# A change to a kernel

A Trainium2 kernel in Tile for eight cores. Each change is traced through the code before it is run; then its result is given, and at the end why.

## The inputs

From the reference program:

~~~python
D_MODEL = 1024
BATCH = 1
SEQ = 2048
DEPTH = 1
D_MIX = 2 * D_MODEL
M_WIDTH = D_MIX // 2
M_HEADS = 4
M_HD = M_WIDTH // M_HEADS
M_CHUNK = 64
CONV_K = 4
A_WIDTH = D_MIX - M_WIDTH
A_HEADS = 8
A_VHD = A_WIDTH // A_HEADS
A_QKD = A_VHD // 2
Q_BLOCK = 128
N_BUCKETS = 32
MAX_DIST = 128
EPS = 1e-6
SPLIT_SIZES = (M_WIDTH, M_WIDTH, M_WIDTH, M_WIDTH, M_WIDTH, M_HEADS, M_HEADS,
               A_WIDTH, A_WIDTH, A_WIDTH, A_WIDTH)
D_IN = 5 * M_WIDTH + 2 * M_HEADS + 4 * A_WIDTH
kernel_name = "hymba_mlstm_diffattn_hybrid"
_drawn_inputs = setup_float32
def setup_float32(seed: int = 0) -> dict:
    key = jax.random.key(0)
    ks = jax.random.split(key, 20)
    f32 = jnp.float32
    nrm = lambda k, s: jax.random.normal(k, s, f32)
    return {
        "x": nrm(ks[0], (BATCH, SEQ, D_MODEL)),
        "c": nrm(ks[1], (BATCH, D_MODEL)),
        "norm_w": 1.0 + 0.02 * nrm(ks[2], (DEPTH, D_MODEL)),
        "w_ada": 0.3 * D_MODEL ** -0.5 * nrm(ks[3], (DEPTH, D_MODEL, 3 * D_MODEL)),
        "b_ada": 0.01 * nrm(ks[4], (DEPTH, 3 * D_MODEL)),
        "w_in": D_MODEL ** -0.5 * nrm(ks[5], (DEPTH, D_MODEL, D_IN)),
        "b_i": 0.1 * nrm(ks[6], (DEPTH, M_HEADS)),
        "b_f": jnp.linspace(3.0, 6.0, M_HEADS, dtype=f32)[None, :] + 0.1 * nrm(ks[7], (DEPTH, M_HEADS)),
        "conv_q_w": CONV_K ** -0.5 * nrm(ks[8], (DEPTH, CONV_K, M_WIDTH)),
        "conv_k_w": CONV_K ** -0.5 * nrm(ks[9], (DEPTH, CONV_K, M_WIDTH)),
        "m_norm_w": 1.0 + 0.02 * nrm(ks[10], (DEPTH, M_WIDTH)),
        "lambda_q1": 0.1 * nrm(ks[11], (DEPTH, A_QKD)),
        "lambda_k1": 0.1 * nrm(ks[12], (DEPTH, A_QKD)),
        "lambda_q2": 0.1 * nrm(ks[13], (DEPTH, A_QKD)),
        "lambda_k2": 0.1 * nrm(ks[14], (DEPTH, A_QKD)),
        "a_norm_w": 1.0 + 0.02 * nrm(ks[15], (DEPTH, A_VHD)),
        "rel_bias": 0.5 * nrm(ks[16], (N_BUCKETS, A_HEADS)),
        "w_out": D_MIX ** -0.5 * nrm(ks[17], (DEPTH, D_MIX, D_MODEL)),
        "final_norm_w": 1.0 + 0.02 * nrm(ks[18], (D_MODEL,)),
    }
def setup_float32(seed=0):
    import zlib
    import numpy as np
    out = dict(_drawn_inputs(seed))
    spreads = {}
    factors = {'norm_w': 8.0,
     'b_ada': 8.0,
     'b_i': 200.0,
     'b_f': 2.739,
     'conv_q_w': 4.28,
     'conv_k_w': 4.174,
     'm_norm_w': 150.683,
     'lambda_q1': 6.966,
     'lambda_k1': 8.0,
     'lambda_q2': 8.0,
     'lambda_k2': 8.0,
     'a_norm_w': 120.134,
     'rel_bias': 5.043,
     'final_norm_w': 25.344}
    for name, (base, spread) in spreads.items():
        noise = np.random.default_rng([zlib.crc32(name.encode()), seed]).standard_normal(out[name].shape)
        drawn = base * np.exp(spread * noise) if base else spread * noise
        out[name] = __import__('jax').numpy.asarray(drawn.astype(out[name].dtype))
    for name, factor in factors.items():
        out[name] = (out[name] * factor).astype(out[name].dtype)
    return out
def setup_inputs():
    return {k: jnp.asarray(v).astype(jnp.bfloat16) for k, v in setup_float32(0).items()}
~~~

## The kernel

This version passes the check below.

~~~python
import numpy as np
import ml_dtypes
import concourse.bass as bass
from concourse import mybir
from concourse.kernels.custom_comms.mesh import tile_mesh_allgather_device, tile_mesh_alltoall_device
F32 = mybir.dt.float32
BF = mybir.dt.bfloat16
FH = mybir.dt.float16
AF = mybir.ActivationFunctionType
ALU = mybir.AluOpType
AX = mybir.AxisListType
G8 = [list(range(8))]
LN64 = float(np.log(64.0))
def input_shard_spec():
    c8 = ("core_a", "core_b", "hbm")
    h4 = ("core_a", "core_b")
    return {
        "w_ada": (None, None, c8),
        "b_ada": (None, c8),
        "b_i": (None, h4),
        "b_f": (None, h4),
        "conv_q_w": (None, None, h4),
        "conv_k_w": (None, None, h4),
        "rel_bias": (None, c8),
    }
def _consts():
    ident = np.eye(128, dtype=np.float32)
    tri = np.triu(np.ones((128, 128), np.float32))
    anti = np.ascontiguousarray(ident[::-1])
    mask = np.where(tri > 0, 0.0, -1e30).astype(np.float32)
    n = np.arange(383) - 127
    nn = np.maximum(n, 1).astype(np.float32)
    large = 16 + (np.log(nn / 16.0) / np.log(8.0) * 16).astype(np.int32)
    bucket = np.where(n < 16, np.maximum(n, 0), np.minimum(large, 31))
    oh = np.zeros((33, 383), np.float32)
    for i in range(383):
        if n[i] < 0:
            oh[32, i] = -60000.0
        else:
            oh[bucket[i], i] += 1.0
            oh[31, i] -= 1.0
    pm = np.zeros((8, 128, 8), np.float32)
    for p in range(8):
        for r in range(8):
            if r // 2 == p // 2:
                pm[p, :, r] = 0.5
    return ident, tri, anti, mask, np.ascontiguousarray(oh[:, ::-1]), pm
def kernel(tc, ins, outs):
    nc = tc.nc
    out = outs[0]
    ident_n, tri_n, anti_n, mask_n, oh_n, pm_n = _consts()
    c_f32 = nc.inline_tensor(np.concatenate([ident_n, tri_n], 1), name="c_f32")
    c_bf = nc.inline_tensor(np.concatenate([ident_n, mask_n], 1).astype(ml_dtypes.bfloat16), name="c_bf")
    c_fh = nc.inline_tensor(np.concatenate([ident_n, anti_n], 1).astype(np.float16), name="c_fh")
    c_oh = nc.inline_tensor(oh_n, name="c_oh")
    c_pm = nc.inline_tensor(pm_n, name="c_pm")
    val_d = nc.dram_tensor("val_d", [383], FH, kind="Internal")
    x = ins["x"][0]
    w_in = ins["w_in"][0].rearrange("(k p) n -> p k n", p=128)
    pid = nc.sync.partition_id()
    hid = pid // 2
    from contextlib import ExitStack
    with ExitStack() as es:
        OV = es.enter_context(tc.tile_pool(name="over", bufs=1))
        P = es.enter_context(tc.tile_pool(name="keep", bufs=1))
        R = es.enter_context(tc.tile_pool(name="rot", bufs=2))
        PS = es.enter_context(tc.tile_pool(name="ps", bufs=2, space=bass.MemoryType.PSUM))
        K = 1024
        RB = 56 * K
        RC = 88 * K
        def ov(shape, dt, name, off):
            return OV.tile(shape, dt, name=name, offset=off)
        def sbk():
            return PS.tile([128, 512], F32, name="sbk", tag="sbk", bufs=4)
        def mid():
            return PS.tile([128, 512], F32, name="mid", tag="mid")
        def sm():
            return PS.tile([128, 512], F32, name="sm", tag="sm")
        rows = P.tile([16, 128], BF, name="rows")
        nc.sync.dma_start(out=rows[0:8, :], in_=ins["c"][0].rearrange("(k p) -> k p", p=128))
        nc.sync.dma_start(out=rows[8:16, :], in_=ins["norm_w"][0].rearrange("(k p) -> k p", p=128))
        cf = P.tile([128, 256], F32, name="cf")
        nc.scalar.dma_start(out=cf[:], in_=c_f32[:, :])
        identf, tri = cf[:, 0:128], cf[:, 128:256]
        xo = ov([128, 2, 1024], BF, "xo", RC)
        nc.sync.dma_start(out=xo[:], in_=x[bass.ds(pid * 256, 256), :].rearrange("(a p) d -> p a d", p=128))
        wada = ov([128, 8, 384], BF, "wada", RC + 4 * K)
        nc.sync.dma_start(out=wada[:], in_=ins["w_ada"][0].rearrange("(k p) n -> p k n", p=128))
        bada = P.tile([3, 128], BF, name="bada")
        nc.scalar.dma_start(out=bada[:], in_=ins["b_ada"][0].rearrange("(j p) -> j p", p=128))
        cb = P.tile([128, 256], BF, name="cb")
        nc.scalar.dma_start(out=cb[:], in_=c_bf[:, :])
        identb, maskb = cb[:, 0:128], cb[:, 128:256]
        ch = P.tile([128, 256], FH, name="ch")
        nc.scalar.dma_start(out=ch[:], in_=c_fh[:, :])
        identh, antih = ch[:, 0:128], ch[:, 128:256]
        xt = [ov([128, 4, 1024], BF, f"xt{q}", RB + 8 * K * q) for q in range(4)]
        for q in range(4):
            nc.sync.dma_start(out=xt[q][:], in_=x[512 * q : 512 * q + 512, :].rearrange("(a p) d -> p a d", p=128))
        w = ov([128, 8, 1410], BF, "w", 32 * K)
        A0 = 5128
        for dst, src, n in (
            (0, hid * 256, 256), (256, hid * 256 + 1024, 256),
            (512, pid * 128 + A0, 128), (640, pid * 128 + (A0 + 1024), 128),
            (768, pid * 128 + 2048, 128), (896, pid * 128 + 3072, 128), (1024, pid * 128 + 4096, 128),
            (1152, pid * 128 + (A0 + 2048), 128), (1280, pid * 128 + (A0 + 3072), 128),
            (1408, hid + 5120, 1), (1409, hid + 5124, 1),
        ):
            nc.sync.dma_start(out=w[:, :, dst : dst + n], in_=w_in[:, :, bass.ds(src, n)])
        cw = P.tile([4, 512], BF, name="cw")
        nc.scalar.dma_start(out=cw[:, 0:256], in_=ins["conv_q_w"][0])
        nc.scalar.dma_start(out=cw[:, 256:512], in_=ins["conv_k_w"][0])
        lamr = P.tile([1, 4, 64], BF, name="lamr")
        for i, k in enumerate(("lambda_q1", "lambda_q2", "lambda_k1", "lambda_k2")):
            nc.scalar.dma_start(out=lamr[:, i, :], in_=ins[k][:, :])
        oh = ov([33, 383], F32, "oh", 54 * K + 256)
        nc.scalar.dma_start(out=oh[:], in_=c_oh[:, :])
        rbb = P.tile([32, 1], BF, name="rbb")
        nc.scalar.dma_start(out=rbb[:], in_=ins["rel_bias"][:, :])
        nwr = P.tile([9, 128], BF, name="nwr")
        nc.scalar.dma_start(out=nwr[0:8, :], in_=ins["m_norm_w"][0].rearrange("(k p) -> k p", p=128))
        nc.scalar.dma_start(out=nwr[8:9, :], in_=ins["a_norm_w"][:, :])
        gbr = P.tile([1, 2], BF, name="gbr")
        nc.scalar.dma_start(out=gbr[:, 0:1], in_=ins["b_i"][:, :])
        nc.scalar.dma_start(out=gbr[:, 1:2], in_=ins["b_f"][:, :])
        pmt = P.tile([128, 8], F32, name="pmt")
        nc.sync.dma_start(out=pmt[:], in_=c_pm[bass.ds(pid, 1), :, :].rearrange("a p r -> p (a r)"))
        neghalf = P.tile([128, 64], F32, name="neghalf")
        nc.gpsimd.memset(neghalf[:], -0.5)
        onesr = P.tile([1, 128], F32, name="onesr")
        nc.gpsimd.memset(onesr[:], 1.0)
        ones2 = P.tile([128, 128], F32, name="ones2")
        nc.gpsimd.memset(ones2[:], 1.0)
        thc = P.tile([8, 128], F32, name="thc")
        nc.scalar.activation(out=thc[:], in_=rows[0:8, :], func=AF.Tanh, scale=0.5)
        sc8 = P.tile([16, 128], F32, name="sc8")
        nc.vector.tensor_copy(out=sc8[:], in_=rows[:])
        nc.vector.scalar_tensor_tensor(out=sc8[0:8, :], in0=thc[:], scalar=1.0, in1=rows[0:8, :], op0=ALU.add, op1=ALU.mult)
        pt = sm()
        nc.tensor.transpose(pt[:, 0:16], sc8[:], identf[0:16, 0:16])
        cT = P.tile([128, 8], FH, name="cT")
        nc.scalar.activation(out=cT[:], in_=pt[:, 0:8], func=AF.Copy, scale=0.5)
        nwT = P.tile([128, 8], F32, name="nwT")
        nc.scalar.copy(out=nwT[:], in_=pt[:, 8:16])
        badf = P.tile([3, 128], F32, name="badf")
        nc.vector.tensor_copy(out=badf[:], in_=bada[:])
        pm_ = sm()
        nc.tensor.transpose(pm_[:, 8:11], badf[:], identf[0:3, 0:3])
        bcol = P.tile([128, 3], F32, name="bcol")
        nc.vector.tensor_copy(out=bcol[:], in_=pm_[:, 8:11])
        pm2 = sm()
        for j in range(3):
            for k in range(8):
                nc.tensor.matmul(pm2[:, j : j + 1], wada[:, k, j * 128 : j * 128 + 128], cT[:, k : k + 1], start=(k == 0), stop=(k == 7))
        own = P.tile([128, 5], F32, name="own")
        nc.vector.tensor_tensor(out=own[:, 0:3], in0=pm2[:, 0:3], in1=bcol[:], op=ALU.add)
        ss = P.tile([128, 2], F32, name="ss")
        sqj = ov([128, 1024], BF, "sqj", RC + 10 * K)
        for a in range(2):
            nc.scalar.activation(out=sqj[:], in_=xo[:, a, :], func=AF.Square, accum_out=ss[:, a : a + 1])
        nc.gpsimd.tensor_scalar(out=ss[:], in0=ss[:], scalar1=1.0 / 1024, scalar2=1e-6, op0=ALU.mult, op1=ALU.add)
        nc.gpsimd.tensor_tensor(out=own[:, 3:5], in0=ss[:], in1=neghalf[:, 0:2], op=ALU.pow)
        pr = sm()
        nc.tensor.transpose(pr[0:5, 0:128], own[:], identf)
        agin = P.tile([5, 128], F32, name="agin")
        nc.vector.tensor_copy(out=agin[:], in_=pr[0:5, 0:128])
        agout = ov([5, 8, 128], F32, "agout", RC + 12 * K)
        tile_mesh_allgather_device(tc, agout[:], agin[:], "R p f -> S p R f", replica_groups=G8)
        pg = sm()
        for r in range(8):
            nc.tensor.transpose(pg[:, 5 * r : 5 * r + 5], agout[:, r, :], identf[0:5, 0:5])
        pgv = pg[:, 0:40].rearrange("p (r c) -> p r c", c=5)
        md = P.tile([128, 40], F32, name="md")
        nc.vector.tensor_copy(out=md[:, 0:16].rearrange("p (r c) -> p r c", c=2), in_=pgv[:, :, 3:5])
        nc.vector.tensor_copy(out=md[:, 16:40].rearrange("p (r c) -> p r c", c=3), in_=pgv[:, :, 0:3])
        shiftT = md[:, 16:24]
        gT = P.tile([128, 8], F32, name="gT")
        nc.vector.scalar_tensor_tensor(out=gT[:], in0=md[:, 24:32], scalar=1.0, in1=nwT[:], op0=ALU.add, op1=ALU.mult)
        es.enter_context(tc.manual_schedule(engines={mybir.EngineType.PE}))
        hT = ov([128, 8, 2048], FH, "hT", 0)
        for cch in range(4):
            dg = R.tile([128, 4, 128], FH, name="dgx")
            for t in range(4):
                nc.gpsimd.tensor_scalar(out=dg[:, t, :], in0=identh, scalar1=md[:, 4 * cch + t : 4 * cch + t + 1], scalar2=None, op0=ALU.mult)
            for k in range(8):
                ph = mid()
                for t in range(4):
                    nc.tensor.matmul(ph[:, t * 128 : t * 128 + 128], xt[cch][:, t, k * 128 : k * 128 + 128], dg[:, t, :], start=True, stop=True)
                dst = hT[:, k, cch * 512 : cch * 512 + 512]
                if k % 2:
                    nc.vector.tensor_scalar(out=dst, in0=ph[:], scalar1=gT[:, k : k + 1], scalar2=shiftT[:, k : k + 1], op0=ALU.mult, op1=ALU.add)
                else:
                    nc.scalar.activation(out=dst, in_=ph[:], func=AF.Identity, scale=gT[:, k : k + 1], bias=shiftT[:, k : k + 1])
        pcw = sm()
        pcb = PS.tile([128, 1024], BF, name="pcb", tag="sm")
        for j in range(4):
            nc.tensor.transpose(pcb[:, 4 * j : 4 * j + 4], cw[:, 128 * j : 128 * j + 128], identb[0:4, 0:4])
        nwf = P.tile([9, 128], F32, name="nwf")
        nc.vector.tensor_copy(out=nwf[:], in_=nwr[:])
        nc.tensor.transpose(pcw[:, 16:25], nwf[:], identf[0:9, 0:9])
        lp = P.tile([1, 2, 64], F32, name="lp")
        nc.vector.tensor_tensor(out=lp[:], in0=lamr[:, 0:2, :], in1=lamr[:, 2:4, :], op=ALU.mult)
        ls = P.tile([1, 8], F32, name="ls")
        nc.vector.tensor_reduce(out=ls[:, 0:2], in_=lp[:], axis=AX.X, op=ALU.add)
        nc.scalar.activation(out=ls[:, 2:4], in_=ls[:, 0:2], func=AF.Exp)
        nc.vector.tensor_tensor(out=ls[:, 4:5], in0=ls[:, 3:4], in1=ls[:, 2:3], op=ALU.subtract)
        nc.vector.tensor_scalar(out=ls[:, 4:5], in0=ls[:, 4:5], scalar1=0.2, scalar2=None, op0=ALU.subtract)
        nc.vector.tensor_copy(out=ls[:, 5:7], in_=gbr[:])
        nc.tensor.matmul(pcw[:, 25:28], onesr[:], ls[:, 4:7], start=True, stop=True)
        sconst = P.tile([128, 28], F32, name="sconst")
        nc.vector.tensor_copy(out=sconst[:, 0:16], in_=pcb[:, 0:16])
        nc.vector.tensor_copy(out=sconst[:, 16:28], in_=pcw[:, 16:28])
        lamv = P.tile([128, 2], F32, name="lamv")
        nc.vector.memset(lamv[:], 1.0)
        nc.vector.tensor_copy(out=lamv[:, 1:2], in_=sconst[:, 25:26])
        rbx = P.tile([33, 1], F32, name="rbx")
        nc.vector.memset(rbx[:], 1.0)
        nc.vector.tensor_copy(out=rbx[0:32, :], in_=rbb[:])
        pv = sm()
        nc.tensor.matmul(pv[0:1, 0:383], rbx[:], oh[:], start=True, stop=True)
        vrow = P.tile([1, 383], FH, name="vrow")
        nc.vector.tensor_copy(out=vrow[:], in_=pv[0:1, 0:383])
        nc.scalar.dma_start(out=val_d[:].unsqueeze(0), in_=vrow[:])
        bt = P.tile([128, 256], FH, name="bt")
        nc.scalar.dma_start(out=bt[:], in_=bass.AP(val_d, 0, [[1, 128], [1, 256]]))
        wsc = P.tile([128, 9], F32, name="wsc")
        nc.vector.tensor_scalar(out=wsc[:, 0:8], in0=sconst[:, 16:24], scalar1=0.25, scalar2=None, op0=ALU.mult)
        nc.vector.tensor_scalar(out=wsc[:, 8:9], in0=sconst[:, 24:25], scalar1=0.4, scalar2=None, op0=ALU.mult)
        wo = ov([128, 16, 1024], BF, "wo", RB)
        nc.sync.dma_start(out=wo[:], in_=ins["w_out"][0].rearrange("(k p) n -> p k n", p=128))
        qks, vms = {}, {}
        halo = P.tile([128, 4, 4], BF, name="halo")
        nc.gpsimd.memset(halo[:], 0.0)
        aq = P.tile([128, 2048], FH, name="aq")
        kz = [P.tile([128, 2048], FH, name=f"kz{m}") for m in range(2)]
        nc.gpsimd.memset(kz[0][64:128, :], 0.0)
        nc.gpsimd.memset(kz[1][0:64, :], 0.0)
        va = P.tile([128, 16, 128], FH, name="va")
        gm = P.tile([128, 16, 128], BF, name="gm")
        ga = P.tile([128, 16, 128], BF, name="ga")
        gat = P.tile([128, 16, 2], F32, name="gat")
        dgc = P.tile([128, 16, 128], BF, name="dgc")
        for i in range(16):
            nc.vector.tensor_scalar(out=dgc[:, i, :], in0=identb, scalar1=sconst[:, i : i + 1], scalar2=None, op0=ALU.mult)
        def pgate(tp):
            t0 = tp * 2
            pz = sm()
            for t in range(2):
                tt = t0 + t
                for k in range(8):
                    nc.tensor.matmul(pz[:, t * 130 : t * 130 + 130], hT[:, k, tt * 128 : tt * 128 + 128], w[:, k, 1280:1410], start=(k == 0), stop=(k == 7))
            pzv = pz[:, 0:260].rearrange("p (t f) -> p t f", t=2)
            ta = R.tile([128, 2, 128], BF, name="ta")
            nc.scalar.activation(out=ta[:], in_=pzv[:, :, 0:128], func=AF.Tanh, scale=0.5)
            nc.vector.scalar_tensor_tensor(out=ga[:, t0 : t0 + 2, :], in0=ta[:], scalar=1.0, in1=pzv[:, :, 0:128], op0=ALU.add, op1=ALU.mult)
            nc.vector.tensor_copy(out=gat[:, t0 : t0 + 2, :], in_=pzv[:, :, 128:130])
        def proj(cch):
            tk = slice(cch * 512, cch * 512 + 512)
            qk = OV.tile([128, 4, 512], BF, name="qk", offset=RC, bufs=2)
            vm = R.tile([128, 4, 129], BF, name="vm")
            nc.gpsimd.memset(vm[:, :, 128:129], 1.0)
            qks[cch], vms[cch] = qk, vm
            raws = {}
            def conv(j):
                y = mid()
                for tp in range(4):
                    nc.tensor.matmul(y[:], dgc[:, 4 * j + tp, :], raws[j][:, 1 + tp : 513 + tp], start=(tp == 0), stop=(tp == 3))
                th = R.tile([128, 512], BF, name="cth", bufs=2)
                nc.scalar.activation(out=th[:], in_=y[:], func=AF.Tanh, scale=0.5)
                nc.vector.scalar_tensor_tensor(out=qk[:, j, :], in0=th[:], scalar=1.0, in1=y[:], op0=ALU.add, op1=ALU.mult)
            def group(col):
                ph = mid()
                for k in range(8):
                    nc.tensor.matmul(ph[:], w[:, k, col : col + 128], hT[:, k, tk], start=(k == 0), stop=(k == 7))
                    if k % 2 and k < 7:
                        yield 1024
                return ph
            ph = yield from group(512)
            nc.scalar.activation(out=aq[:, tk], in_=ph[:], func=AF.Copy, scale=0.125)
            yield 1024
            ph = yield from group(640)
            nc.scalar.copy(out=kz[0][0:64, tk], in_=ph[0:64, :])
            nc.vector.tensor_copy(out=kz[1][64:128, tk], in_=ph[64:128, :])
            yield 1024
            for j in range(4):
                ph = yield from group(j * 128)
                raw = R.tile([128, 516], BF, name="raw", bufs=2)
                nc.gpsimd.tensor_copy(out=raw[:, 0:4], in_=halo[:, j, :])
                nc.scalar.copy(out=raw[:, 4:516], in_=ph[:])
                nc.gpsimd.tensor_copy(out=halo[:, j, :], in_=raw[:, 512:516])
                raws[j] = raw
                yield 1024
                if j:
                    conv(j - 1)
                    yield 2048
            for t in range(4):
                tt = cch * 4 + t
                pb = mid()
                for k in range(8):
                    nc.tensor.matmul(pb[:], hT[:, k, tt * 128 : tt * 128 + 128], w[:, k, 768:1280], start=(k == 0), stop=(k == 7))
                    if k % 2 and k < 7:
                        yield 1024
                nc.scalar.copy(out=vm[:, t, 0:128], in_=pb[:, 0:128])
                nc.vector.tensor_copy(out=va[:, tt, :], in_=pb[:, 384:512])
                tz = R.tile([128, 256], BF, name="tz")
                nc.scalar.activation(out=tz[:], in_=pb[:, 128:384], func=AF.Tanh, scale=0.5)
                u = R.tile([128, 128], BF, name="u")
                nc.vector.scalar_tensor_tensor(out=u[:], in0=tz[:, 128:256], scalar=1.0, in1=pb[:, 256:384], op0=ALU.add, op1=ALU.mult)
                nc.vector.scalar_tensor_tensor(out=gm[:, tt, :], in0=tz[:, 0:128], scalar=1.0, in1=u[:], op0=ALU.add, op1=ALU.mult)
                yield 1024
                if t == 0:
                    conv(3)
                    yield 2048
        stage = [P.tile([128, 8, 256], BF, name=f"stage{i}") for i in range(2)]
        def segs_of(qb):
            ke = (qb + 1) * 128
            return [(s0, min(s0 + 512, ke)) for s0 in range(0, ke, 512)]
        def s_unit(qb, st, si, m):
            s0, s1 = segs_of(qb)[si]
            n = s1 - s0
            w0 = max(qb - 1, 0) * 128
            qs = slice(qb * 128, qb * 128 + 128)
            ps = sbk()
            lo = max(s0, w0)
            near = lo < s1
            nc.tensor.matmul(ps[:, 0:n], aq[:, qs], kz[m][:, s0:s1], start=True, stop=not near)
            if near:
                bo = lo - (qb - 1) * 128
                nc.tensor.matmul(ps[:, lo - s0 : n], antih, bt[:, bo : bo + s1 - lo], start=False, stop=True)
            nc.vector.tensor_reduce(out=st["nm"][:, m, si : si + 1], in_=ps[:, 0:n], axis=AX.X, op=ALU.max, negate=True)
            pp = R.tile([128, 512], FH, name="pp", bufs=16)
            nc.scalar.activation(out=pp[:, 0:n], in_=ps[:, 0:n], func=AF.Exp, bias=st["nm"][:, m, si : si + 1], accum_out=st["l"][:, m, si : si + 1])
            st["p"][m, si] = pp
            return n + (s1 - lo if near else 0)
        def s_start(qb):
            return {
                "nm": R.tile([128, 2, 4], F32, name="nm", bufs=3),
                "l": R.tile([128, 2, 4], F32, name="l", bufs=3),
                "p": {},
            }
        def s_end(qb, st):
            ns = len(segs_of(qb))
            nm, l = st["nm"], st["l"]
            cf_ = R.tile([128, 2, 4], F32, name="cf_", bufs=3)
            if ns == 1:
                nc.vector.reciprocal(out=cf_[:, :, 0], in_=l[:, :, 0])
                nc.vector.tensor_tensor(out=cf_[:, :, 0], in0=cf_[:, :, 0], in1=lamv[:], op=ALU.mult)
            else:
                mm = R.tile([128, 2], F32, name="mm")
                nc.vector.tensor_reduce(out=mm[:], in_=nm[:, :, 0:ns], axis=AX.X, op=ALU.min)
                ee = R.tile([128, 2, 4], F32, name="ee")
                nc.vector.tensor_tensor(out=ee[:, :, 0:ns], in0=mm[:].unsqueeze(2).to_broadcast([128, 2, ns]), in1=nm[:, :, 0:ns], op=ALU.subtract)
                nc.scalar.activation(out=ee[:, :, 0:ns], in_=ee[:, :, 0:ns], func=AF.Exp)
                nc.vector.tensor_tensor(out=l[:, :, 0:ns], in0=l[:, :, 0:ns], in1=ee[:, :, 0:ns], op=ALU.mult)
                lt = R.tile([128, 2], F32, name="lt")
                nc.vector.tensor_reduce(out=lt[:], in_=l[:, :, 0:ns], axis=AX.X, op=ALU.add)
                nc.vector.reciprocal(out=lt[:], in_=lt[:])
                nc.vector.tensor_tensor(out=lt[:], in0=lt[:], in1=lamv[:], op=ALU.mult)
                nc.vector.tensor_tensor(out=cf_[:, :, 0:ns], in0=ee[:, :, 0:ns], in1=lt[:].unsqueeze(2).to_broadcast([128, 2, ns]), op=ALU.mult)
            dg = R.tile([128, 2, 4, 128], FH, name="dga")
            for m in range(2):
                for si in range(ns):
                    nc.vector.tensor_scalar(out=dg[:, m, si, :], in0=identh, scalar1=cf_[:, m, si : si + 1], scalar2=None, op0=ALU.mult)
            st["dg"] = dg
            st["po"] = None
        def w_unit(qb, st, g):
            s0, s1 = segs_of(qb)[g]
            n = s1 - s0
            pw = mid()
            for i in range(n // 128):
                for m in range(2):
                    nc.tensor.matmul(pw[:, i * 128 : i * 128 + 128], st["p"][m, g][:, i * 128 : i * 128 + 128], st["dg"][:, m, g, :], start=(m == 0), stop=(m == 1))
            wt = R.tile([128, 512], FH, name="wt", bufs=3)
            nc.scalar.copy(out=wt[:, 0:n], in_=pw[:, 0:n])
            st["wt", g] = wt
            return 2 * n
        def av_unit(qb, st, g):
            s0, s1 = segs_of(qb)[g]
            if g == 0:
                st["po"] = sm()
            po = st["po"]
            for i in range((s1 - s0) // 128):
                kb = g * 4 + i
                nc.tensor.matmul(po[:, 0:128], st["wt", g][:, i * 128 : i * 128 + 128], va[:, kb, :], start=(kb == 0), stop=(kb == qb))
            if s1 == (qb + 1) * 128:
                sq = R.tile([128, 128], BF, name="sqa")
                s2 = R.tile([128, 2], F32, name="s2")
                nc.scalar.activation(out=sq[:], in_=po[:, 0:128], func=AF.Square, accum_out=s2[:, 0:1])
                nc.gpsimd.tensor_scalar(out=s2[:, 0:1], in0=s2[:, 0:1], scalar1=1.0 / 128, scalar2=1e-6, op0=ALU.mult, op1=ALU.add)
                nc.gpsimd.tensor_tensor(out=s2[:, 1:2], in0=s2[:, 0:1], in1=neghalf[:, 0:1], op=ALU.pow)
                nc.vector.scalar_tensor_tensor(out=stage[qb // 8][:, qb % 8, 128:256], in0=po[:, 0:128], scalar=s2[:, 1:2], in1=ga[:, qb, :], op0=ALU.mult, op1=ALU.mult)
            return s1 - s0
        def attn_tail(qb, st):
            ns = len(segs_of(qb))
            for i in range(ns + 1):
                if i:
                    c = av_unit(qb, st, i - 1)
                    if i == ns:
                        return c
                    yield c
                c = w_unit(qb, st, i)
                yield c
        def attn_all():
            prev = None
            for qb in range(16):
                st = s_start(qb)
                tail = attn_tail(*prev) if prev else iter(())
                for si in range(len(segs_of(qb))):
                    for m in range(2):
                        yield s_unit(qb, st, si, m)
                        c = next(tail, None)
                        if c:
                            yield c
                s_end(qb, st)
                yield from tail
                prev = (qb, st)
                if qb % 4 == 3:
                    yield -1
            yield from attn_tail(*prev)
            yield -1
        gg = {}
        def gates():
            li = P.tile([128, 16], F32, name="li")
            nc.vector.tensor_scalar(out=li[:], in0=gat[:, :, 0], scalar1=sconst[:, 26:27], scalar2=None, op0=ALU.add)
            f = P.tile([128, 16], F32, name="f")
            nc.vector.tensor_scalar(out=f[:], in0=gat[:, :, 1], scalar1=sconst[:, 27:28], scalar2=None, op0=ALU.add)
            e = P.tile([128, 16], F32, name="e")
            nc.vector.scalar_tensor_tensor(out=e[:], in0=f[:], scalar=-1.0, in1=f[:], op0=ALU.mult, op1=ALU.max)
            nc.scalar.activation(out=e[:], in_=e[:], func=AF.Exp, scale=-1.0)
            nc.scalar.activation(out=e[:], in_=e[:], func=AF.Ln, bias=1.0)
            lf = P.tile([128, 16], F32, name="lf")
            nc.vector.scalar_tensor_tensor(out=lf[:], in0=f[:], scalar=0.0, in1=e[:], op0=ALU.min, op1=ALU.subtract)
            pc = sm()
            nc.tensor.matmul(pc[:, 0:16], tri, lf[:], start=True, stop=True)
            nc.tensor.matmul(pc[:, 16:32], ones2[:], lf[:], start=True, stop=True)
            tot = P.tile([128, 16], F32, name="tot")
            nc.vector.tensor_copy(out=tot[:], in_=pc[:, 16:32])
            inc = P.tile([128, 17], F32, name="inc")
            nc.vector.memset(inc[:, 0:1], 0.0)
            nc.vector.tensor_tensor_scan(out=inc[:, 1:17], data0=ones2[:, 0:16], data1=tot[:], initial=0.0, op0=ALU.mult, op1=ALU.add)
            B = P.tile([128, 16], F32, name="B")
            nc.vector.tensor_tensor(out=B[:], in0=pc[:, 0:16], in1=inc[:, 0:16], op=ALU.add)
            a = P.tile([128, 16], F32, name="a")
            nc.vector.tensor_tensor(out=a[:], in0=li[:], in1=B[:], op=ALU.subtract)
            pa = sm()
            nc.tensor.transpose(pa[0:16, 0:128], a[:], identf)
            aT = P.tile([16, 128], F32, name="aT")
            nc.vector.tensor_copy(out=aT[:], in_=pa[0:16, 0:128])
            cm = P.tile([16, 128], F32, name="cm")
            nc.vector.tensor_tensor_scan(out=cm[:], data0=aT[:], data1=aT[:], initial=-3e38, op0=ALU.max, op1=ALU.max)
            pb_ = sm()
            nc.tensor.transpose(pb_[0:1, 0:16], cm[:, 127:128], identf[0:16, 0:16])
            cr = P.tile([1, 16], F32, name="cr")
            nc.vector.tensor_copy(out=cr[:], in_=pb_[0:1, 0:16])
            mr = P.tile([1, 17], F32, name="mr")
            nc.vector.memset(mr[:, 0:1], 0.0)
            nc.vector.tensor_tensor_scan(out=mr[:, 1:17], data0=cr[:], data1=cr[:], initial=0.0, op0=ALU.max, op1=ALU.max)
            pd = sm()
            nc.tensor.transpose(pd[0:16, 0:1], mr[:, 0:16], identf[0:1, 0:1])
            mpc = P.tile([16, 1], F32, name="mpc")
            nc.vector.tensor_copy(out=mpc[:], in_=pd[0:16, 0:1])
            Mt = P.tile([128, 128], BF, name="Mt")
            nc.gpsimd.memset(Mt[:], 0.0)
            nc.vector.tensor_scalar(out=Mt[0:16, :], in0=cm[:], scalar1=mpc[:], scalar2=None, op0=ALU.max)
            Mtf = P.tile([16, 128], F32, name="Mtf")
            nc.vector.tensor_copy(out=Mtf[:], in_=Mt[0:16, :])
            mrb = P.tile([1, 17], BF, name="mrb")
            nc.vector.tensor_copy(out=mrb[:], in_=mr[:])
            mrf = P.tile([1, 17], F32, name="mrf")
            nc.vector.tensor_copy(out=mrf[:], in_=mrb[:])
            pe_ = sm()
            nc.tensor.transpose(pe_[:, 0:16], Mtf[:], identf[0:16, 0:16])
            nc.tensor.matmul(pe_[:, 16:33], onesr[:], mrf[:], start=True, stop=True)
            Mc = P.tile([128, 33], F32, name="Mc")
            nc.vector.tensor_copy(out=Mc[:], in_=pe_[:, 0:33])
            M, Mp, Me = Mc[:, 0:16], Mc[:, 16:32], Mc[:, 17:33]
            ex = P.tile([128, 4, 16], F32, name="ex")
            nc.vector.tensor_tensor(out=ex[:, 0, :], in0=Mp, in1=M, op=ALU.subtract)
            nc.vector.tensor_tensor(out=ex[:, 1, :], in0=Mp, in1=Me, op=ALU.subtract)
            nc.vector.scalar_tensor_tensor(out=ex[:, 2, :], in0=a[:], scalar=-LN64, in1=Me, op0=ALU.add, op1=ALU.subtract)
            nc.vector.scalar_tensor_tensor(out=ex[:, 3, :], in0=B[:], scalar=-1.0, in1=M, op0=ALU.mult, op1=ALU.subtract)
            nc.scalar.activation(out=ex[:], in_=ex[:], func=AF.Exp)
            ab = P.tile([128, 16], F32, name="ab")
            nc.vector.tensor_scalar(out=ab[:], in0=a[:], scalar1=-LN64, scalar2=None, op0=ALU.add)
            nidb = P.tile([128, 16], BF, name="nidb")
            nc.vector.tensor_scalar(out=nidb[:], in0=identb[:, 0:16], scalar1=-1.0, scalar2=None, op0=ALU.mult)
            gg.update(wq=ex[:, 0, :], dec=ex[:, 1, :], ws=ex[:, 2, :], em=ex[:, 3, :], ab=ab, Mt=Mt, nidb=nidb)
        C = P.tile([128, 258], F32, name="C")
        nc.gpsimd.memset(C[:], 0.0)
        num = ov([128, 16, 129], F32, "num", RC + 8 * K)
        bs = P.tile([128, 16, 6], F32, name="bs")
        cbf = [None]
        def m_head(c):
            tk = slice(c % 4 * 128, c % 4 * 128 + 128)
            qk = [qks[c // 4][:, j, :] for j in range(4)]
            pd = sm()
            nc.tensor.matmul(pd[:, 0:128], gg["nidb"][:, c : c + 1].to_broadcast([128, 128]), gg["Mt"][:], start=True, stop=False)
            nc.tensor.matmul(pd[:, 0:128], identb, maskb, start=False, stop=True)
            for d in range(2):
                nc.tensor.matmul(pd[:, 128:256], qk[2 + d][:, tk], qk[d][:, tk], start=(d == 0), stop=(d == 1))
            pk = pd[:, 256:384].bitcast(BF)
            if c < 15:
                for d in range(2):
                    nc.tensor.transpose(pk[:, d * 128 : d * 128 + 128], qk[2 + d][:, tk], identb)
            D = R.tile([128, 128], BF, name="D")
            nc.scalar.activation(out=D[:], in_=pd[:, 0:128], func=AF.Exp, bias=gg["ab"][:, c : c + 1])
            W = R.tile([128, 128], BF, name="W")
            nc.vector.tensor_tensor(out=W[:], in0=pd[:, 128:256], in1=D[:], op=ALU.mult)
            kw = None
            if c < 15:
                kw = R.tile([128, 256], BF, name="kw")
                nc.scalar.activation(out=kw[:], in_=pk, func=AF.Copy, scale=gg["ws"][:, c : c + 1])
            return W, kw
        def m_body(c, W, kw):
            tk = slice(c % 4 * 128, c % 4 * 128 + 128)
            qk = [qks[c // 4][:, j, :] for j in range(4)]
            vm = vms[c // 4][:, c % 4, :]
            pn = sm()
            if c:
                for d in range(2):
                    nc.tensor.matmul(pn[:, 129:258], qk[d][:, tk], cbf[0][:, d * 129 : d * 129 + 129], start=(d == 0), stop=(d == 1))
            nc.tensor.matmul(pn[:, 0:129], W[:], vm, start=True, stop=True)
            if c:
                tmp = R.tile([128, 129], F32, name="tmp")
                nc.scalar.activation(out=tmp[:], in_=pn[:, 129:258], func=AF.Copy, scale=gg["wq"][:, c : c + 1])
                nc.vector.tensor_tensor(out=num[:, c, :], in0=pn[:, 0:129], in1=tmp[:], op=ALU.add)
            else:
                nc.vector.tensor_copy(out=num[:, c, :], in_=pn[:, 0:129])
            nc.vector.bn_stats(out=bs[:, c, :], in_=num[:, c, 0:128])
        def m_state(c, kw):
            vm = vms[c // 4][:, c % 4, :]
            pC = sm()
            for d in range(2):
                nc.tensor.matmul(pC[:, d * 129 : d * 129 + 129], kw[:, d * 128 : d * 128 + 128], vm, start=True, stop=True)
            nc.vector.scalar_tensor_tensor(out=C[:], in0=C[:], scalar=gg["dec"][:, c : c + 1], in1=pC[:, 0:258], op0=ALU.mult, op1=ALU.add)
            cn = R.tile([128, 258], BF, name="cn")
            nc.gpsimd.tensor_copy(out=cn[:], in_=C[:])
            return cn
        def mlstm4(cch):
            heads = {}
            for c in range(4 * cch, 4 * cch + 5):
                if c < 4 * cch + 4:
                    heads[c] = m_head(c)
                    yield 768
                p = c - 1
                if p >= 4 * cch:
                    W, kw = heads.pop(p)
                    cn = m_state(p, kw) if p < 15 else None
                    yield 258
                    m_body(p, W, kw)
                    cbf[0] = cn
                    yield 387
            if cch % 2:
                mfinish(cch // 2)
        def mfinish(pc):
            c0 = pc * 8
            b6 = bs[:, c0 : c0 + 8, :]
            st = P.tile([128, 8, 2], F32, name=f"st{pc}")
            t1 = R.tile([128, 8], F32, name="t1")
            t2 = R.tile([128, 8], F32, name="t2")
            nc.vector.tensor_tensor(out=t1[:], in0=b6[:, :, 1], in1=b6[:, :, 4], op=ALU.add)
            nc.vector.tensor_scalar(out=st[:, :, 0], in0=t1[:], scalar1=0.5, scalar2=None, op0=ALU.mult)
            nc.vector.tensor_tensor(out=t2[:], in0=b6[:, :, 1], in1=b6[:, :, 1], op=ALU.mult)
            nc.vector.tensor_tensor(out=t1[:], in0=b6[:, :, 4], in1=b6[:, :, 4], op=ALU.mult)
            nc.vector.tensor_tensor(out=t2[:], in0=t2[:], in1=t1[:], op=ALU.add)
            nc.vector.tensor_tensor(out=t1[:], in0=b6[:, :, 2], in1=b6[:, :, 5], op=ALU.add)
            nc.vector.scalar_tensor_tensor(out=t2[:], in0=t2[:], scalar=64.0, in1=t1[:], op0=ALU.mult, op1=ALU.add)
            nc.vector.tensor_scalar(out=st[:, :, 1], in0=t2[:], scalar1=1.0 / 128, scalar2=None, op0=ALU.mult)
            ev = P.tile([128, 8, 16], F32, name=f"ev{pc}")
            tile_mesh_allgather_device(tc, ev[:], st[:].rearrange("p a b -> p (a b)"), "R p f -> S p R f", replica_groups=G8)
            sel = P.tile([128, 8, 2], F32, name=f"sel{pc}")
            selv = sel[:].rearrange("p a b -> p (a b)")
            nc.vector.tensor_scalar(out=selv, in0=ev[:, 0, :], scalar1=pmt[:, 0:1], scalar2=None, op0=ALU.mult)
            for r in range(1, 8):
                nc.vector.scalar_tensor_tensor(out=selv, in0=ev[:, r, :], scalar=pmt[:, r : r + 1], in1=selv, op0=ALU.mult, op1=ALU.add)
            rr = P.tile([128, 8], F32, name=f"rr{pc}")
            nc.vector.scalar_tensor_tensor(out=rr[:], in0=num[:, c0 : c0 + 8, 128], scalar=-1.0, in1=num[:, c0 : c0 + 8, 128], op0=ALU.mult, op1=ALU.max)
            nc.vector.tensor_tensor(out=rr[:], in0=rr[:], in1=gg["em"][:, c0 : c0 + 8], op=ALU.max)
            nc.vector.reciprocal(out=rr[:], in_=rr[:])
            v = R.tile([128, 8], F32, name="v")
            nc.vector.tensor_tensor(out=v[:], in0=sel[:, :, 0], in1=sel[:, :, 0], op=ALU.mult)
            nc.vector.tensor_tensor(out=v[:], in0=sel[:, :, 1], in1=v[:], op=ALU.subtract)
            nc.vector.tensor_scalar(out=v[:], in0=v[:], scalar1=0.0, scalar2=None, op0=ALU.max)
            nc.vector.tensor_tensor(out=v[:], in0=v[:], in1=rr[:], op=ALU.mult)
            nc.vector.tensor_tensor(out=v[:], in0=v[:], in1=rr[:], op=ALU.mult)
            nc.vector.tensor_scalar(out=v[:], in0=v[:], scalar1=1e-6, scalar2=None, op0=ALU.add)
            nc.gpsimd.tensor_tensor(out=v[:], in0=v[:], in1=neghalf[:, 0:8], op=ALU.pow)
            nc.vector.tensor_tensor(out=rr[:], in0=rr[:], in1=v[:], op=ALU.mult)
            for i in range(8):
                c = c0 + i
                hn = R.tile([128, 128], BF, name="hn")
                nc.vector.tensor_scalar(out=hn[:], in0=num[:, c, 0:128], scalar1=sel[:, i, 0:1], scalar2=rr[:, i : i + 1], op0=ALU.subtract, op1=ALU.mult)
                nc.gpsimd.tensor_tensor(out=stage[pc][:, i, 0:128], in0=hn[:], in1=gm[:, c, :], op=ALU.mult)
        acts = {}
        def a2a(pc):
            act = ov([128, 8, 256], BF, f"act{pc}", 32 * K)
            tile_mesh_alltoall_device(tc, act[:], stage[pc][:], replica_groups=G8)
            acts[pc] = act
        def outp(pc):
            act = acts[pc]
            aT_ = ov([128, 16, 128], BF, f"aT{pc}", 36 * K)
            for g in range(4):
                pk = PS.tile([128, 1024], BF, name="pk2", tag="mid")
                for j in range(4):
                    kt = g * 4 + j
                    nc.tensor.transpose(pk[:, j * 128 : j * 128 + 128], act[:, kt % 8, (kt // 8) * 128 : (kt // 8) * 128 + 128], identb)
                if g < 2:
                    for j in range(4):
                        kt = g * 4 + j
                        nc.vector.tensor_scalar(out=aT_[:, kt, :], in0=pk[:, j * 128 : j * 128 + 128], scalar1=wsc[:, kt : kt + 1], scalar2=None, op0=ALU.mult)
                else:
                    nc.scalar.activation(out=aT_[:, g * 4 : g * 4 + 4, :], in_=pk[:, 0:512], func=AF.Copy, scale=wsc[:, 8:9])
                yield 512
            z = ov([128, 1024], F32, f"z{pc}", 40 * K)
            for hf in range(2):
                py = mid()
                hs = slice(hf * 512, hf * 512 + 512)
                for kt in range(16):
                    nc.tensor.matmul(py[:], aT_[:, kt, :], wo[:, kt, hs], start=(kt == 0), stop=(kt == 15))
                    if kt % 2:
                        yield 1024
                nc.vector.tensor_tensor(out=z[:, hs], in0=py[:], in1=gbc[:, hs], op=ALU.mult)
                nc.gpsimd.tensor_tensor(out=z[:, hs], in0=z[:, hs], in1=xres[:, pc, hs], op=ALU.add)
            zs = P.tile([128, 2], F32, name=f"zs{pc}")
            zj = ov([128, 1024], BF, f"zj{pc}", 46 * K)
            nc.scalar.activation(out=zj[:], in_=z[:], func=AF.Square, accum_out=zs[:, 0:1])
            nc.gpsimd.tensor_scalar(out=zs[:, 0:1], in0=zs[:, 0:1], scalar1=1.0 / 1024, scalar2=1e-6, op0=ALU.mult, op1=ALU.add)
            nc.gpsimd.tensor_tensor(out=zs[:, 1:2], in0=zs[:, 0:1], in1=neghalf[:, 0:1], op=ALU.pow)
            zo = ov([128, 1024], BF, f"zo{pc}", 44 * K)
            nc.vector.scalar_tensor_tensor(out=zo[:], in0=z[:], scalar=zs[:, 1:2], in1=fnw[:], op0=ALU.mult, op1=ALU.mult)
            ev = ov([128, 8, 1024], BF, f"evo{pc}", 16 * K * pc)
            tile_mesh_allgather_device(tc, ev[:], zo[:], "R p f -> S p R f", replica_groups=G8)
            nc.sync.dma_start(out=out[0, pc * 1024 : pc * 1024 + 1024, :].rearrange("(r p) d -> p r d", p=128), in_=ev[:])
        def run(streams):
            live = [[g, tot, 0] for g, tot in streams]
            while live:
                it = min(live, key=lambda v: v[2] / v[1])
                c = next(it[0], None)
                if c is None or c < 0:
                    live.remove(it)
                else:
                    it[2] += c
        for tp in range(8):
            pgate(tp)
        gates()
        run([(proj(0), 49000)])
        att = attn_all()
        atot = [sum(5 * 128 * (qb + 1) + 512 for qb in range(4 * i, 4 * i + 4)) for i in range(4)]
        for cch in range(4):
            st_ = [(att, atot[cch])]
            if cch < 3:
                st_.append((proj(cch + 1), 49000))
                st_.append((mlstm4(cch), 5700))
            else:
                a2a(0)
                xres = ov([128, 2, 1024], BF, "xres", 48 * K)
                for pc in range(2):
                    nc.sync.dma_start(out=xres[:, pc, :], in_=x[bass.ds(pid * 128 + 1024 * pc, 128), :])
                fnw = ov([128, 1024], BF, "fnw", 28 * K + 512)
                nc.sync.dma_start(out=fnw[:], in_=ins["final_norm_w"][:].partition_broadcast(128))
                gcol = md[:, 32:40]
                gbc = ov([128, 1024], F32, "gbc", 52 * K)
                for hf in range(2):
                    pgb = mid()
                    for j in range(4):
                        nc.tensor.matmul(pgb[:, j * 128 : j * 128 + 128], gcol[:, 4 * hf + j : 4 * hf + j + 1].to_broadcast([128, 128]), identf, start=True, stop=True)
                    nc.vector.tensor_copy(out=gbc[:, hf * 512 : hf * 512 + 512], in_=pgb[:])
                st_.append((mlstm4(3), 4000))
                st_.append((outp(0), 18500))
            run(st_)
        run([(att, 1)])
        a2a(1)
        run([(outp(1), 1)])
~~~

## The check

Each version is built for the chip and then run in the instruction-level simulator with its race detector on. The run must end, and the outputs must be finite and agree with the reference within bounds. A version can fail by a data race, a semaphore race, a deadlock, NaN or inf, wrong values, a read of memory that it has not written, or a refusal by the build. The simulator fills memory that was never written with NaN and refuses most reads of bytes that still belong to an earlier tile. Tile gives a tile its slot at its first write; tiles of one tag take their slots in the order in which the code first writes them, while other ready work may be reordered; a deadlock over slots is found when the kernel is built.

## Change 1, to the kernel above

~~~diff
--- before.py
+++ after.py
@@ -178,19 +178,26 @@
         nc.vector.scalar_tensor_tensor(out=gT[:], in0=md[:, 24:32], scalar=1.0, in1=nwT[:], op0=ALU.add, op1=ALU.mult)
         es.enter_context(tc.manual_schedule(engines={mybir.EngineType.PE}))
         hT = ov([128, 8, 2048], FH, "hT", 0)
+        dgx = []
         for cch in range(4):
-            dg = R.tile([128, 4, 128], FH, name="dgx")
+            dg = R.tile([128, 4, 128], FH, name="dgx", bufs=4)
+            dgx.append(dg)
             for t in range(4):
-                nc.gpsimd.tensor_scalar(out=dg[:, t, :], in0=identh, scalar1=md[:, 4 * cch + t : 4 * cch + t + 1], scalar2=None, op0=ALU.mult)
-            for k in range(8):
-                ph = mid()
-                for t in range(4):
-                    nc.tensor.matmul(ph[:, t * 128 : t * 128 + 128], xt[cch][:, t, k * 128 : k * 128 + 128], dg[:, t, :], start=True, stop=True)
-                dst = hT[:, k, cch * 512 : cch * 512 + 512]
-                if k % 2:
-                    nc.vector.tensor_scalar(out=dst, in0=ph[:], scalar1=gT[:, k : k + 1], scalar2=shiftT[:, k : k + 1], op0=ALU.mult, op1=ALU.add)
-                else:
-                    nc.scalar.activation(out=dst, in_=ph[:], func=AF.Identity, scale=gT[:, k : k + 1], bias=shiftT[:, k : k + 1])
+                eng = nc.gpsimd if cch > 1 else nc.vector
+                eng.tensor_scalar(out=dg[:, t, :], in0=identh, scalar1=md[:, 4 * cch + t : 4 * cch + t + 1], scalar2=None, op0=ALU.mult)
+        def hgen(a, b):
+            for cch in range(a, b):
+                dg = dgx[cch]
+                for k in range(8):
+                    ph = mid()
+                    for t in range(4):
+                        nc.tensor.matmul(ph[:, t * 128 : t * 128 + 128], xt[cch][:, t, k * 128 : k * 128 + 128], dg[:, t, :], start=True, stop=True)
+                    dst = hT[:, k, cch * 512 : cch * 512 + 512]
+                    if k % 2:
+                        nc.vector.tensor_scalar(out=dst, in0=ph[:], scalar1=gT[:, k : k + 1], scalar2=shiftT[:, k : k + 1], op0=ALU.mult, op1=ALU.add)
+                    else:
+                        nc.scalar.activation(out=dst, in_=ph[:], func=AF.Identity, scale=gT[:, k : k + 1], bias=shiftT[:, k : k + 1])
+                    yield 512
         pcw = sm()
         pcb = PS.tile([128, 1024], BF, name="pcb", tag="sm")
         for j in range(4):
@@ -242,6 +249,13 @@
         dgc = P.tile([128, 16, 128], BF, name="dgc")
         for i in range(16):
             nc.vector.tensor_scalar(out=dgc[:, i, :], in0=identb, scalar1=sconst[:, i : i + 1], scalar2=None, op0=ALU.mult)
+        def pgates(a, b):
+            for tp in range(a, b):
+                yield from pgate(tp)
+        def gates_late():
+            for _ in range(16):
+                yield 1000
+            yield from gates()
         def pgate(tp):
             t0 = tp * 2
             pz = sm()
@@ -249,11 +263,14 @@
                 tt = t0 + t
                 for k in range(8):
                     nc.tensor.matmul(pz[:, t * 130 : t * 130 + 130], hT[:, k, tt * 128 : tt * 128 + 128], w[:, k, 1280:1410], start=(k == 0), stop=(k == 7))
+                if t == 0:
+                    yield 1040
             pzv = pz[:, 0:260].rearrange("p (t f) -> p t f", t=2)
             ta = R.tile([128, 2, 128], BF, name="ta")
             nc.scalar.activation(out=ta[:], in_=pzv[:, :, 0:128], func=AF.Tanh, scale=0.5)
             nc.vector.scalar_tensor_tensor(out=ga[:, t0 : t0 + 2, :], in0=ta[:], scalar=1.0, in1=pzv[:, :, 0:128], op0=ALU.add, op1=ALU.mult)
             nc.vector.tensor_copy(out=gat[:, t0 : t0 + 2, :], in_=pzv[:, :, 128:130])
+            yield 1040
         def proj(cch):
             tk = slice(cch * 512, cch * 512 + 512)
             qk = OV.tile([128, 4, 512], BF, name="qk", offset=RC, bufs=2)
@@ -405,12 +422,15 @@
             for qb in range(16):
                 st = s_start(qb)
                 tail = attn_tail(*prev) if prev else iter(())
+                i = 0
                 for si in range(len(segs_of(qb))):
                     for m in range(2):
                         yield s_unit(qb, st, si, m)
-                        c = next(tail, None)
-                        if c:
-                            yield c
+                        i += 1
+                        for _ in range(2 if i >= 3 else 0):
+                            c = next(tail, None)
+                            if c:
+                                yield c
                 s_end(qb, st)
                 yield from tail
                 prev = (qb, st)
@@ -430,6 +450,7 @@
             nc.scalar.activation(out=e[:], in_=e[:], func=AF.Ln, bias=1.0)
             lf = P.tile([128, 16], F32, name="lf")
             nc.vector.scalar_tensor_tensor(out=lf[:], in0=f[:], scalar=0.0, in1=e[:], op0=ALU.min, op1=ALU.subtract)
+            yield 512
             pc = sm()
             nc.tensor.matmul(pc[:, 0:16], tri, lf[:], start=True, stop=True)
             nc.tensor.matmul(pc[:, 16:32], ones2[:], lf[:], start=True, stop=True)
@@ -442,12 +463,14 @@
             nc.vector.tensor_tensor(out=B[:], in0=pc[:, 0:16], in1=inc[:, 0:16], op=ALU.add)
             a = P.tile([128, 16], F32, name="a")
             nc.vector.tensor_tensor(out=a[:], in0=li[:], in1=B[:], op=ALU.subtract)
+            yield 512
             pa = sm()
             nc.tensor.transpose(pa[0:16, 0:128], a[:], identf)
             aT = P.tile([16, 128], F32, name="aT")
             nc.vector.tensor_copy(out=aT[:], in_=pa[0:16, 0:128])
             cm = P.tile([16, 128], F32, name="cm")
             nc.vector.tensor_tensor_scan(out=cm[:], data0=aT[:], data1=aT[:], initial=-3e38, op0=ALU.max, op1=ALU.max)
+            yield 512
             pb_ = sm()
             nc.tensor.transpose(pb_[0:1, 0:16], cm[:, 127:128], identf[0:16, 0:16])
             cr = P.tile([1, 16], F32, name="cr")
@@ -455,6 +478,7 @@
             mr = P.tile([1, 17], F32, name="mr")
             nc.vector.memset(mr[:, 0:1], 0.0)
             nc.vector.tensor_tensor_scan(out=mr[:, 1:17], data0=cr[:], data1=cr[:], initial=0.0, op0=ALU.max, op1=ALU.max)
+            yield 512
             pd = sm()
             nc.tensor.transpose(pd[0:16, 0:1], mr[:, 0:16], identf[0:1, 0:1])
             mpc = P.tile([16, 1], F32, name="mpc")
@@ -468,6 +492,7 @@
             nc.vector.tensor_copy(out=mrb[:], in_=mr[:])
             mrf = P.tile([1, 17], F32, name="mrf")
             nc.vector.tensor_copy(out=mrf[:], in_=mrb[:])
+            yield 512
             pe_ = sm()
             nc.tensor.transpose(pe_[:, 0:16], Mtf[:], identf[0:16, 0:16])
             nc.tensor.matmul(pe_[:, 16:33], onesr[:], mrf[:], start=True, stop=True)
@@ -640,10 +665,9 @@
                     live.remove(it)
                 else:
                     it[2] += c
-        for tp in range(8):
-            pgate(tp)
-        gates()
-        run([(proj(0), 49000)])
+        run([(hgen(0, 2), 1)])
+        run([(hgen(2, 4), 8200), (pgates(0, 4), 8300)])
+        run([(pgates(4, 8), 5000), (proj(0), 49000), (gates_late(), 60000)])
         att = attn_all()
         atot = [sum(5 * 128 * (qb + 1) + 512 for qb in range(4 * i, 4 * i + 4)) for i in range(4)]
         for cch in range(4):
~~~

### Trace

1. The hunks, in diff order.
 - `dgx` gets `bufs=4`. All four diagonals are built up front, two on VectorE and two on GpSimd. The `hT` loop becomes `hgen(a, b)`, yielding 512 per `mid` tile.
 - New wrappers `pgates` and `gates_late` (16 yields of 1000, then `gates()`).
 - `pgate` becomes a generator with two yields of 1040, one of them while `pz` (tag `sm`) is open.
 - `attn_all`: the tail starts from the third `s_unit`, two steps at a time.
 - `gates` yields 512 at five points.
 - The driver: three `run` calls replace the `pgate` loop, `gates()` and the lone `proj(0)`.

2. Diagonals. Each tile is 4*128*2 = 1024 B, so the tag goes from 2 KiB to 4 KiB. All four are written before any is read and none needs a recycled slot. `eng.tensor_scalar` on VectorE reads fp16 `identh` and an fp32 `[128,1]` scalar from `md`, all in SBUF, which is legal there. Every `md` column 0..15 is written by the copy from `pgv[:, :, 3:5]`. Nothing is wrong here.

3. Does the deferred `hgen` read `xt` after `wo` has taken its bytes? `xt` covers RB..RB+32K and `wo` is `ov(..., "wo", RB)`, 16*1024*2 = 32 KiB, the same span. The `wo` DMA is now traced before the `hgen` matmuls. A tile gets its slot at its first write, and the release of `xt` depends on all its accessors, the later matmuls included. The DMA can therefore be held until those are done. Those matmuls need `xt` and `dg`, and the instructions that read `ph` after them need `gT`; the producers of all three do not depend on `wo`, so holding the DMA closes no printed cycle. How the builder handles a fixed offset traced in this order is not printed; no finding rests on it.

4. `hT` ranges. `run([(hgen(0, 2), 1)])` writes tokens 0..1023. The second run's `pgates(0, 4)` reads `tt` 0..7, which is tokens 0..1023: written. `hgen(2, 4)` writes 1024..2047 and that run ends only when both streams are exhausted, since `while live` continues until each returns. The third run's `pgates(4, 8)` reads `tt` 8..15, and `proj(0)` reads tokens 0..511: all written. `hgen` uses tag `mid` and `pgate` uses `sm`, so their tiles do not compete.

5. Third run: does `gates()` start after every `pgate` has written `gat`? The old code had `for tp in range(8): pgate(tp)` and then `gates()`. The new order comes from `min(live, key=lambda v: v[2] / v[1])`, so the stream with the smallest cost/total advances.
 - `pgates(4, 8)`, total 5000: the ratio after 0, 1, 2, 3 steps is 0, 0.208, 0.416, 0.624. It needs 8 working steps, at 2 per `tp`; the eighth starts at 7280/5000 = 1.456.
 - `gates_late`, total 60000: each filler step adds 0.0167. After 16 of them it stands at 16000/60000 = 0.267, and the next call enters `gates()`.
 - `proj(0)` costs 24576 + 8192 + 16384 = 49152 over 49000 and passes 0.267 about a quarter of the way through.

 When `gates_late` is the minimum at 0.267, `pgates` has been called at 0 and at 0.208 and stands at 0.416. Only `tp` 4 is complete.

6. Contents of `gat` at that point. `nc.vector.tensor_copy(out=gat[:, t0 : t0 + 2, :], ...)` has been traced for `tp` 0..3 in the second run and for `tp` 4 here: columns 0..9. Columns 10..15 belong to `tp` 5, 6, 7, traced later. The first line of `gates` is `nc.vector.tensor_scalar(out=li[:], in0=gat[:, :, 0], ...)`, all 16 columns, and `f` reads `gat[:, :, 1]` the same way. Can a memset cover it? `gat = P.tile([128, 16, 2], F32, name="gat")` has none; only `halo`, parts of `kz`, and the constants are set. Can Tile's tracking repair the order? Dependencies follow the traced order, so the read comes first and the later copies are writes after a read; they are held behind `li` and `f`. The six columns are unwritten on every schedule.

7. Consequence. The simulator fills unwritten bytes with NaN, so if the read were let through, `li`, `f`, then `e`, `lf` would carry NaN in columns 10..15. `nc.tensor.matmul(pc[:, 0:16], tri, lf[:])` and the `inc` scan would carry it on to `a` and `ex`, used from chunk 10 on in `m_head`. The first event is the read itself.

8. Could `sm` deadlock before that? `gates` holds `pc`, `pa`, `pb_`, `pd`, `pe_` in turn, and an open `pz` would leave one slot. `gates` runs from 0.267 to 18560/60000 = 0.309, all below 0.416, so the third `pgates` step comes after it. At that time `tp` 4 has finished its reads of `pz`. No `pz` is half filled while `gates` runs.

9. Attention tail. `pp` has 16 slots; at `qb` = 15 the previous block holds 2*4 = 8 and the new one takes 8. `yield from tail` drains the previous block before the next `s_start`, so the delayed start fits. For `qb` 0..3 there are two `s_unit` calls, `i` never reaches 3, and the tail runs after `s_end`; that allocates a second `dga`, and the tag has two. `w_unit` still precedes its `av_unit`.

10. Weighing. The slots and operands hold, and `hT` is written ahead of each reader. The weights in the third `run` invert the intent: a larger total makes a stream advance faster, so `gates_late` overtakes `pgates(4, 8)`. The forecast is failure at the read of `gat[:, 10:16, :]`, never written before `li` and `f`, certain on every schedule.

Verdict before the run: it reads memory that it has not written, or goes out of bounds (chance of passing: 4 in 100).

### Result

The version read memory that it had not written, or went out of bounds.

~~~text
concourse.bass_interp.WorkerFailure: Worker process crashed during simulation: 1 (exit code 1), 2 (exit code 1), 3 (exit code 1), 4 (exit code 1), 5 (exit code 1), 6 (exit code 1), 7 (exit code 1), 8 (exit code 1)
Worker 1 raised RuntimeError: Attempt to read data for sbuf tensor gat_317 (id: 63) accessed memory that's partially uninitialized
(The other workers' errors are in this exception's `raised`, and on stderr.)
~~~

## Trying a fix

Steps 5 to 7 hold: `gat_317` is `gat`, whose columns 10 to 15 are unwritten when `gates` reads all 16. The repair must start the eighth `pgates(4, 8)` step before `gates_late` reaches 16000/60000; its total in the third `run` supplies that and keeps `gates` inside `proj(0)`.

~~~diff
--- before.py
+++ after.py
@@ -668,5 +668,5 @@
         run([(hgen(0, 2), 1)])
         run([(hgen(2, 4), 8200), (pgates(0, 4), 8300)])
-        run([(pgates(4, 8), 5000), (proj(0), 49000), (gates_late(), 60000)])
+        run([(pgates(4, 8), 40000), (proj(0), 49000), (gates_late(), 60000)])
         att = attn_all()
         atot = [sum(5 * 128 * (qb + 1) + 512 for qb in range(4 * i, 4 * i + 4)) for i in range(4)]
~~~

The eighth `pgates` step now starts at 7280/40000 = 0.182 and the stream stands at 0.208 when it ends, below 0.267, so all 16 columns are copied before `li` is traced. No `pz` is open during `gates`, `proj(0)` takes no `sm` tile, and no space is added. The remaining risk is a fault further on, in the deferred `hgen` under `wo` or the delayed attention tail; both counts hold. Chance of passing: 89 in 100.

The patched version passed the check.

The pass confirms that all of `gat` is written before `gates` reads it, and that no second fault lay behind it in the simulator; the patched version was not run on a chip. The patch cures the fault and keeps the change but for that one total; `pgates(4, 8)` is only packed into an earlier part of `proj(0)`. The order still rests on weights: `yield from pgates(4, 8)` ahead of `gates()` in one stream would fix it structurally.

## Why change 1 failed

The deciding rule comes from the code: the `run` weights fix the order of tracing, and Tile's dependencies follow that order. A producer traced after its reader becomes a write after a read. In the original kernel `for tp in range(8): pgate(tp)` stood before `gates()`.

A chip would be harmed: the traced order has `li` and `f` read leftover SBUF bytes in six columns, and the gates would be wrong (not run).

The trace in hindsight. The forecast was right. Steps 5 and 6 decided it; 0.208, 0.416, 0.267 and the 49152 of `proj` recount correctly. The list of memsets in step 6 is too short, since `vm`, `inc`, `mr`, `Mt` and `C` are set too; `gat` still has none, so its conclusion stands.

The words "Steps 5 to 7 hold" under the fix are too wide by the list in step 6; the repair does not rest on it.

Step 3 left open how the builder treats `wo` over `xt`. Tile keeps overlapping first writes in program order, so the `wo` DMA waits for the last use of `xt`. The patched version leaves that part, `dgx` and the attention tail as the change had them, and its pass agrees with steps 2, 3 and 9. It agrees with step 8 only in part: the new weight has `pgates(4, 8)` finished before `gates` starts, so step 8's case was not run to its end.

To carry over. When straight-line phases become weighted streams, compute each stream's ratio at the moment the consumer is entered, and check that every producer trip it reads has already been traced; a filler count orders two streams only together with their totals.
